# Two blocks: windowed attention with convolution, routed experts, then gated mixing

A Trainium2 kernel in Tile, and a series of changes to it. Each change is traced through the code, then its result is given.

Python loops unroll two network blocks over 512 tokens of width 1024. The projections split each fp32 operand into `hi` and `lo` parts in F32R, and `mm3` accumulates three products of these parts in PSUM. SP streams weights into `wr` slots of pool `wp`, ACT and DVE split them ahead of use, PE multiplies, and ACT and DVE empty the PSUM banks. A `Filler` interleaves attention work with the projection chunks, and expert weights are loaded early into slots of pools `bp`, `bp2` and `wp`. The code runs under `manual_schedule`; Tile supplies the semaphores and gives a slot to a tile's first write once the slot's earlier owner is released.

## The inputs

The reference program's inputs, by name, type and shape:

~~~text
x: float32 [1, 512, 1024]
c: float32 [1, 1024]
ctx: float32 [1, 256, 1024]
c_ctx: float32 [1024]
w_mod: float32 [1, 1024, 6144]
b_mod: float32 [1, 6144]
norm1_g: float32 [1, 1024]
w_in: float32 [1, 1024, 6656]
attn_sink: float32 [1, 4, 4]
conv_w: float32 [1, 3, 1024]
w_proj_attn: float32 [1, 1024, 1024]
w_proj_conv: float32 [1, 1024, 1024]
w_out: float32 [1, 1024, 1024]
norm2_g: float32 [1, 1024]
w_router: float32 [1, 1024, 16]
w_exp_gate: float32 [1, 16, 1024, 1024]
w_exp_up: float32 [1, 16, 1024, 1024]
w_exp_down: float32 [1, 16, 1024, 1024]
final_norm_g: float32 [1024]
p_2: float32 [1, 1, 512, 256]
norm_g_2: float32 [1, 1024]
w_in_2: float32 [1, 1024, 8192]
b_in_2: float32 [1, 8192]
a_ln_g_2: float32 [1, 1024]
a_ln_b_2: float32 [1, 1024]
a_ws_2: float32 [1, 8, 128, 128]
a_bs_2: float32 [1, 8, 128]
b_conv_w_2: float32 [1, 31, 1024]
b_conv_b_2: float32 [1, 1024]
b_gn_g_2: float32 [1, 1024]
b_gn_b_2: float32 [1, 1024]
w_pa_2: float32 [1, 1024, 1024]
w_pb_2: float32 [1, 1024, 1024]
w_out_2: float32 [1, 1024, 1024]
ple_norm_g_2: float32 [1, 1024]
w_ple_gate_2: float32 [1, 1024, 1024]
w_ple_2: float32 [1, 256, 1024]
final_g_2: float32 [1024]
~~~

## The kernel

This version passes the check below. Parts that the changes do not touch are left out, as marked.

~~~python
from contextlib import ExitStack
import numpy as np
import concourse.bass as bass
import concourse.tile as tile
from concourse import mybir
from concourse._compat import with_exitstack
F32 = mybir.dt.float32
F32R = mybir.dt.float32r
AF = mybir.ActivationFunctionType
OP = mybir.AluOpType
PSUM = bass.MemoryType.PSUM
T, D, L, HD, NE, CAP = 512, 1024, 256, 64, 16, 64
KT = D // 128
NT = T // 128
NEG = -1e30
def _layout(*parts):
    out, off = {}, 0
    for name, n in parts:
        out[name] = slice(off, off + n)
        off += n
    out["total"] = off
    return out
CL = _layout(("ident", 128), ("sel", 2), ("iota", 64),
             ("cos", NT * HD), ("sin", NT * HD), ("mask", 896), ("cmask", 128))
def _constants():
    c = np.zeros((128, CL["total"]), np.float32)
    p = np.arange(128)
    c[:, CL["ident"]] = np.eye(128, dtype=np.float32)
    for i in range(2):
        c[:, CL["sel"].start + i] = (p % 32 == i)
    t = np.arange(T)
    inv = np.float32(10000.0) ** (-np.arange(16, dtype=np.float32) / np.float32(16))
    ar = (t // 64).astype(np.float32)[:, None] * inv[None]
    ac = (t % 64).astype(np.float32)[:, None] * inv[None]
    ang = np.concatenate([ar, ar, ac, ac], -1)
    sgn = np.where((np.arange(64) % 32) < 16, np.float32(-1), np.float32(1))
    c[:, CL["cos"]] = np.cos(ang).reshape(NT, 128, 64).transpose(1, 0, 2).reshape(128, -1)
    c[:, CL["sin"]] = (np.sin(ang) * sgn).reshape(NT, 128, 64).transpose(1, 0, 2).reshape(128, -1)
    q, k = p[:, None], p[None, :]
    prev = np.where(k >= q, 0.0, NEG).astype(np.float32)
    nxt = np.where(k <= q, 0.0, NEG).astype(np.float32)
    z = np.zeros((128, 128), np.float32)
    z2 = np.zeros((128, 256), np.float32)
    c[:, CL["mask"]] = np.concatenate([z2, prev, z, nxt, z2], 1)
    c[:, CL["cmask"]] = ((q // 64) >= (k // 64))
    c[:, CL["iota"]] = np.arange(1, 65)[None]
    return c
@with_exitstack
def tile_two_blocks(ctx: ExitStack, tc: tile.TileContext, a, out, dbg=None):
    nc = tc.nc
    dbg = dbg or {}
    ACT, DVE, PE, POOL, SP = nc.scalar, nc.vector, nc.tensor, nc.gpsimd, nc.sync
    ctx.enter_context(tc.manual_schedule())
    cp = ctx.enter_context(tc.tile_pool(name="cp", bufs=1))
    bp = ctx.enter_context(tc.tile_pool(name="bp", bufs=10))
    wp = ctx.enter_context(tc.tile_pool(name="wp", bufs=2))
    def big(name, shape, dt=F32):
        return bp.tile([128] + shape, dt, name=name, tag="B")
    def flat(name):
        v = a[name]
        if len(v.shape) > 1:
            names = " ".join(f"d{i}" for i in range(len(v.shape)))
            v = v.rearrange(f"{names} -> ({names})")
        return v
    def rows(name):
        v = flat(name)
        return v.rearrange("(r p) -> r p", p=128), v.shape[0] // 128
    def brow(name, off, n):
        return bass.AP(tensor=a[name].tensor, offset=a[name].offset + off, ap=[[0, 128], [1, n]])
    def dump(name, src):
        if name in dbg:
            SP.dma_start(out=dbg[name], in_=src)
    kvp = ExitStack()
    pe_ = ExitStack()
    ep = pe_.enter_context(tc.tile_pool(name="ep", bufs=6))
    pa = ExitStack()
    psA = pa.enter_context(tc.tile_pool(name="psA", bufs=6, space=PSUM))
    cur = {"ps": psA}
    def bank(name="pb", shape=(512,), dt=F32):
        return cur["ps"].tile([128] + list(shape), dt, name=name, tag="b")
    def bank2(name="s2"):
        return cur["ps"].tile([128, 1024], F32, name=name, tag="s2", bufs=1)
    nc0 = CL["cos"].start
    cst = cp.tile([128, nc0], F32, name="cst")
    ACT.dma_start(out=cst, in_=a["consts"][:, 0:nc0])
    def C(name):
        s = CL[name]
        return cst[:, s] if s.stop <= nc0 else cst2[:, s.start - nc0:s.stop - nc0]
    ident = C("ident")
    vc = ep.tile([16, 128], F32, name="vc", tag="vc", bufs=1)
    for i, n in enumerate(("c", "c_ctx")):
        ACT.dma_start(out=vc[8 * i:8 * i + 8], in_=rows(n)[0])
    x_d = a["x"][0].rearrange("(t p) d -> p t d", p=128)
    xb = [big(f"x{i}", [2, D]) for i in range(2)]
    cb = big("ctx", [2, D])
    for i in range(2):
        SP.dma_start(out=xb[i], in_=x_d[:, 2 * i:2 * i + 2])
    SP.dma_start(out=cb, in_=a["ctx"][0].rearrange("(t p) d -> p t d", p=128))
    groups = [["norm1_g", "b_mod", "conv_w", "norm2_g", "b_conv_b_2", "b_gn_g_2", "b_gn_b_2",
               "final_norm_g", "norm_g_2"],
# ... lines 101 to 120 left out
    def mod_load(n):
        ws = []
        for half in range(2):
            w = ep.tile([128, 4, 512], F32, name="wm", tag="wm")
            SP.dma_start(out=w, in_=w_mod[half * 512:half * 512 + 512, n * 512:n * 512 + 512]
                         .rearrange("(k p) n -> p k n", p=128))
            ws.append(w)
        return ws
    mws = {n: mod_load(n) for n in (0, 2, 1)}
    DVE.memset(vt[3], 0.0)
    cols = [cp.tile([128, 128], F32, name=f"cols{gi}") for gi in range(4)]
    def column(name, i, n=1):
        gi, r = col[name]
        return cols[gi][:, r + i:r + i + n]
    def ctap(tap, ct):
        r = tap * 8 + ct
        gi, r = (1, used[1] + r) if r < c1 else ((2, r - c1) if r < c1 + 128 else (3, r - c1 - 128))
        return cols[gi][:, r:r + 1]
    def brows(tag, name, off=0, n=D, q=None):
        t_ = gp.tile([128, n], F32, name=tag + name, tag=tag)
        (q or POOL).dma_start(out=t_, in_=brow(name, off, n))
        return t_
    mhalf = cp.tile([128, 1], F32, name="mhalf")
    DVE.memset(mhalf, -0.5)
    def power(dst):
        POOL.tensor_tensor(dst, dst, mhalf.to_broadcast(list(dst.shape)), op=OP.pow)
    def rstd(dst, src, n, eps):
        DVE.tensor_scalar(dst, src, 1.0 / n, eps, op0=OP.mult, op1=OP.add)
        power(dst)
    class Weights:
        def __init__(self, specs, allocs=None):
            self.allocs = {} if allocs is None else allocs
            self.specs, self.raw, self.parts = specs, {}, {}
            self.nd = self.ns = 0
        def load(self, upto):
            while self.nd <= min(upto, len(self.specs) - 1):
                w, c0 = self.specs[self.nd][:2]
                k = w.shape[0] // 128
                raw = wp.tile([128, k, 256], F32, name="wr", tag="wr")
                SP.dma_start(out=raw, in_=w[:, c0:c0 + 256].rearrange("(k p) n -> p k n", p=128))
                self.raw[self.nd] = raw
                self.nd += 1
        def begin(self):
            while True:
# ... lines 165 to 167 left out
                kind = (self.specs[i] + (None,))[2]
                raw = self.raw.pop(i)
                if kind != "raw":
                    break
                self.parts[i] = raw
            sh = list(raw.shape[1:])
            if kind in self.allocs:
                hi, lo = self.allocs[kind](sh)
            else:
                hi = wp.tile([128] + sh, F32R, name="wh", tag="wh")
                lo = wp.tile([128] + sh, F32R, name="wl", tag="wl")
            self.parts[i] = (hi, lo)
            self.load(i + 2)
            return raw, hi, lo
        def steps(self, i, n=4):
            if i < self.ns or i >= len(self.specs):
                return []
            st = []
            def step(j):
                if not st:
                    st.extend(self.begin())
                raw, hi, lo = st
                k = raw.shape[1] // n
                ks = slice(k * j, k * j + k)
                ACT.activation(hi[:, ks], raw[:, ks], AF.Copy)
                DVE.tensor_sub(lo[:, ks], raw[:, ks], hi[:, ks].bitcast(F32))
            return [lambda j=j: step(j) for j in range(n)]
        def split(self, upto):
            while self.ns <= min(upto, len(self.specs) - 1):
                for f in self.steps(self.ns):
                    f()
        def get(self, i):
            if i not in self.parts and self.specs[i][2:] == ("raw",):
                assert self.ns == i
                self.load(i)
                self.ns += 1
                return self.raw.pop(i)
            self.split(i)
            return self.parts.pop(i)
    class Split:
        def __init__(self, name, n, alloc=None, k=KT):
            alloc = alloc or big
            self.per = 2048 // n
            nb = -(-k // self.per)
            self.h = [alloc(f"{name}h{i}", [self.per, n], F32R) for i in range(nb)]
            self.l = [alloc(f"{name}l{i}", [self.per, n], F32R) for i in range(nb)]
        def hi(self, k, s=slice(None)):
            return self.h[k // self.per][:, k % self.per, s]
        def lo(self, k, s=slice(None)):
            return self.l[k // self.per][:, k % self.per, s]
        def put(self, k, src, s=slice(None)):
            ACT.activation(self.hi(k, s), src, AF.Copy)
            DVE.tensor_sub(self.lo(k, s), src, self.hi(k, s).bitcast(F32))
    def mm3(ps, ah, al, bh, bl, first, last):
        PE.matmul(ps, ah, bh, start=first, stop=False)
        PE.matmul(ps, ah, bl, start=False, stop=False)
        PE.matmul(ps, al, bh, start=False, stop=last)
    def gemm_ct(ps, w, m, xs, nk=KT):
        wh, wl = w
        ms = slice(m * 128, m * 128 + 128)
        for k in range(nk):
            mm3(ps, wh[:, k, ms], wl[:, k, ms], xs.hi(k), xs.lo(k), k == 0, k == nk - 1)
            yield
    def gemm_tc(ps, w, t, xs, nk=KT):
        wh, wl = w
        ts = slice(t * 128, t * 128 + 128)
        for k in range(nk):
            mm3(ps, xs.hi(k, ts), xs.lo(k, ts), wh[:, k], wl[:, k], k == 0, k == nk - 1)
            if k % 2:
                yield
    def run(gen):
        for _ in gen:
            pass
    RATE = 1.75
    class Filler:
        def __init__(self):
            self.q, self.late, self.acc = [], [], 0.0
        def add(self, gen):
            self.q.append(gen)
        def defer(self, steps, fn):
            self.late.append([steps, fn])
# ... lines 249 to 263 left out
        def share(self, rate):
            self.acc += rate
            n = int(self.acc)
            self.acc -= n
            self.fill(n)
        def flush(self):
            while self.late:
                self.late.pop(0)[1]()
        def drain(self):
            self.fill(1e9)
        def run(self, gen):
            for _ in gen:
                self.tick()
    F = Filler()
    p_ = bank()
    PE.transpose(p_[:, :16], vc, ident[:16, :16])
    sT = cp.tile([128, KT, 32], F32, name="sT")
    DVE.memset(sT, 0.0)
    ACT.activation(sT[:, :, 0:2], p_[:, :16].rearrange("p (i k) -> p k i", i=2), AF.Silu)
    modc = cp.tile([128, 48, 2], F32, name="modc")
    def put_cols(gi, n=128):
        p_ = bank()
        PE.transpose(p_[:, :n], vt[gi][:n], ident[:n, :n])
        ACT.activation(cols[gi][:, :n], p_[:, :n], AF.Copy)
    def mod_rows4(n, ws):
# ... lines 289 to 293 left out
        mr = ep.tile([128, 512], F32, name="mr", tag="mr", bufs=2)
        ACT.activation(mr, p_, AF.Copy)
        return mr
    def mod_cols(n, mr):
        p_ = bank()
        for j in range(4):
            PE.matmul(p_[:, 2 * j:2 * j + 2], mr[:, j * 128:j * 128 + 128], C("sel"), start=True, stop=True)
        DVE.tensor_add(modc[:, 4 * n:4 * n + 4, :], p_[:, 0:8].rearrange("p (a b) -> p a b", b=2),
                       column("b_mod", 4 * n, 4)[:, :, None].to_broadcast([128, 4, 2]))
    ss = cp.tile([128, 6], F32, name="ss")
    rs = cp.tile([128, 6], F32, name="rs")
    xt = [big(f"xt{i}", [4, 512]) for i in range(2)]
    ct_ = big("ctxT", [8, 256])
    def src6(t):
        return xb[t // 2][:, t % 2] if t < 4 else cb[:, t - 4]
# ... lines 309 to 315 left out
    specs = [(w_in, 1024), (w_in, 1280), (w_in, 0)]
    mods = [(w_mod, 2048 + 256 * i, "raw") for i in range(16)]
    specs.append(mods.pop(0))
    for g in range(4):
# ... lines 320 to 329 left out
    W = Weights(specs, wallocs)
    ci = [0]
    def nextw():
        i = ci[0]
        ci[0] += 1
        return i, W.get(i)
    W.load(0)
    mws[3] = mod_load(3)
    W.load(1)
    for d_, v in loads[2:]:
        SP.dma_start(out=d_, in_=v)
    cst2 = cp.tile([128, CL["cmask"].start - nc0], F32, name="cst2", tag="cst2")
    SP.dma_start(out=cst2, in_=a["consts"][:, nc0:CL["cmask"].start])
    sink = cp.tile([128, 16], F32, name="sink")
    SP.dma_start(out=sink, in_=brow("attn_sink", 0, 16))
    wr_ = cp.tile([128, KT, 16], F32, name="wr_")
    SP.dma_start(out=wr_, in_=a["w_router"][0].rearrange("(k p) e -> p k e", p=128))
    identr = cp.tile([128, 128], F32R, name="identr")
    DVE.tensor_copy(identr, ident)
    for k in range(KT):
        p_ = bank()
        for i in range(4):
            PE.transpose(p_[:, i * 128:i * 128 + 128], src6(i)[:, k * 128:k * 128 + 128], ident)
        if k % 2:
            ACT.activation(xt[k // 4][:, k % 4], p_, AF.Copy)
        else:
            DVE.tensor_copy(xt[k // 4][:, k % 4], p_)
    for k in range(0, KT, 2):
        p_ = bank("pb", (2, 256))
        for j in range(2):
            for i in range(2):
                PE.transpose(p_[:, j, i * 128:i * 128 + 128],
                             src6(4 + i)[:, (k + j) * 128:(k + j) * 128 + 128], ident)
        ACT.activation(ct_[:, k:k + 2], p_, AF.Copy)
    put_cols(0, 56)
    ga1 = cp.tile([128, 8, 2], F32, name="ga1")
    hc = Split("hc", 256)
    hx = Split("hx", 512)
    def gain1(k0):
        ks = slice(k0, k0 + 4)
        DVE.tensor_scalar(ga1[:, ks], modc[:, 8 + k0:12 + k0, :], 1.0, None, op0=OP.add)
        DVE.tensor_mul(ga1[:, ks], ga1[:, ks], column("norm1_g", k0, 4)[:, :, None].to_broadcast([128, 4, 2]))
    full = big("full", [4, 512])
    def modulated(dst, t_, k, i):
        sc, sh = ga1[:, k, i:i + 1], modc[:, k, i:i + 1]
        l = full[:, k % 4, 0:t_.shape[-1]]
        ACT.activation(dst.hi(k), t_, AF.Identity, bias=sh, scale=sc)
        DVE.tensor_scalar(l, t_, sc, sh, op0=OP.mult, op1=OP.add)
        DVE.tensor_sub(dst.lo(k), l, dst.hi(k).bitcast(F32))
    for q, n in enumerate((0, 2, 1, 3)):
        mr = mod_rows4(n, mws[n])
        mod_cols(n, mr)
        if q == 1:
            gain1(0)
            for k in range(4):
                modulated(hc, ct_[:, k], k, 1)
            W.split(0)
        if q == 2:
            for k in range(4):
# ... lines 389 to 396 left out
    kv = kvp.enter_context(tc.tile_pool(name="kv", bufs=1, reuse_waits="tile"))
    sp = pa.enter_context(tc.tile_pool(name="spA", bufs=2, reuse_waits="tile"))
    def rope(ps, t0):
        r = sp.tile([128, 2, 4, 64], F32, name="rope", tag="rope", bufs=1)
        s = sp.tile([128, 2, 4, 64], F32, name="ropes", tag="ropes", bufs=1)
# ... lines 402 to 413 left out
    kT = [kv.tile([128, 2, 768], F32R, name=f"kT{g}", tag=f"kT{g}") for g in range(4)]
    V = kv.tile([128, 6, 256], F32, name="V", tag="V")
    _, wk = nextw()
    _, wv = nextw()
    def k_gemm(part, t0, src):
# ... lines 419 to 422 left out
        if part == 2:
            kr = sp.tile([128, 2, 4, 64], F32, name="rope", tag="rope", bufs=1)
# ... lines 425 to 433 left out
    def v_gemm(part, t0, src):
        pv = bank("pv", (2, 256))
        for j in range(2):
            run(gemm_tc(pv[:, j], wv, t0 + j, src))
        ACT.activation(V[:, 2 * part:2 * part + 2, :], pv, AF.Copy)
# ... lines 439 to 463 left out
    sink8 = cp.tile([128, 16], F32, name="sink8")
# ... lines 465 to 469 left out
    def ahead(nxt, step):
        if nxt and step in (6, 8, 10, 12):
            nxt.pop(0)()
    def q_group(g):
# ... lines 474 to 487 left out
        for tp in range(2):
# ... lines 489 to 494 left out
            qst = sp.tile([128, 2, 4, 2, 64], F32R, name="qst", tag="qst", bufs=1)
            ACT.activation(qst[:, :, :, 0, :], qr, AF.Copy)
            DVE.tensor_sub(qst[:, :, :, 1, :], qr, qst[:, :, :, 0, :].bitcast(F32))
            F.defer(9, lambda tp=tp, qst=qst: q_T(tp, qst))
    def ct_chunk(xs, post, hooks=None):
        i, w = nextw()
        nxt = W.steps(i + 1)
# ... lines 502 to 510 left out
    def mod256(n, pool):
# ... lines 512 to 517 left out
        mr = pool.tile([128, 256], F32, name="mr", tag="mr", bufs=1)
# ... lines 519 to 529 left out
    def conv_posts(j):
        zt = []
        def post_u(m, p_):
            if not m:
                zt.append(sp.tile([128, 2, 514], F32, name="zs", tag="zs", bufs=1))
# ... lines 535 to 547 left out
        def post_b(m, p_):
            y = yT[(2 * j + m) // 4][:, (2 * j + m) % 4]
            DVE.tensor_mul(y, p_, y)
        return post_u, post_c, post_b
    class Block:
        def __init__(self, g, b):
# ... lines 554 to 557 left out
            if b == NT - 1:
                self.lo, self.co, self.s0, self.mask = 256, 0, 0, C("mask")[:, 0:512]
                self.keys = [4, 5] + kb
            else:
                self.lo, self.co, self.s0 = 512 - nl, 512, 512 - nl
                self.mask = C("mask")[:, 896 - n:]
                self.keys = kb + [4, 5]
            self.P = []
        def scores(self, i):
            g, kb, nl, n, lo, co = self.g, self.kb, self.nl, self.n, self.lo, self.co
            if not i:
                self.m4 = sp.tile([128, 4], F32, name="m4", tag="m4")
                self.sm = sp.tile([128, 4], F32, name="sm", tag="sm")
            m4, sm = self.m4, self.sm
            s2 = bank2()
            q = qTs[g][:, i, self.b * 128:self.b * 128 + 128]
            for z in range(2):
                PE.matmul(s2[:, lo:lo + nl], q, kT[g][:, z, kb[0] * 128:kb[0] * 128 + nl], start=(z == 0),
                          stop=(z == 1))
            for z in range(2):
                PE.matmul(s2[:, co:co + 256], q, kT[g][:, z, 512:768], start=(z == 0), stop=(z == 1))
            p_ = sp.tile([128, 640], F32, name="P", tag="P", bufs=8)
            self.P.append(p_)
            DVE.tensor_tensor_reduce(p_[:, :n], s2[:, self.s0:self.s0 + n], self.mask, 1.0,
                                     sink8[:, 4 * g + i:4 * g + i + 1], op0=OP.add, op1=OP.max,
                                     accum_out=m4[:, i:i + 1])
            DVE.tensor_scalar(m4[:, i:i + 1], m4[:, i:i + 1], -0.125, None, op0=OP.mult)
            ACT.activation(p_[:, :n], p_[:, :n], AF.Exp, bias=m4[:, i:i + 1], scale=0.125, accum_out=sm[:, i:i + 1])
        def normalize(self):
            g, sm = self.g, self.sm
            e4 = sp.tile([128, 4], F32, name="e4", tag="e4")
# ... lines 589 to 594 left out
        def values(self):
# ... lines 596 to 598 left out
            for kk in range(nk + 1):
                last = pt
                if kk < nk:
                    p_ = bank("pT", (4, 128))
                    for i in range(4):
                        PE.transpose(p_[:, i, :], self.P[i][:, kk * 128:kk * 128 + 128], ident)
                    pt = sp.tile([128, 2, 2, 128], F32, name="PT", tag="PT", bufs=2)
                    ACT.activation(pt, p_.rearrange("p (i h) q -> p i h q", h=2), AF.Copy)
# ... lines 607 to 614 left out
    def order():
        n = 1
        yield mod256(0, sp)
        for g in range(4):
            if g < 3:
                yield q_group(g + 1)
                yield mod256(n, sp)
                n += 1
            for post in conv_posts(g):
                yield ct_chunk(hx, post)
                if n < 16:
                    yield mod256(n, sp)
# ... lines 627 to 653 left out
    gp = ctx.enter_context(tc.tile_pool(name="gp", bufs=1, reuse_waits="tile"))
    pq2 = ExitStack()
    bp2 = pq2.enter_context(tc.tile_pool(name="bp2", bufs=6, reuse_waits="tile"))
    tp = pq2.enter_context(tc.tile_pool(name="tp", bufs=4, reuse_waits="tile"))
    pb = ExitStack()
    cur["ps"] = pb.enter_context(tc.tile_pool(name="psB", bufs=8, space=PSUM, reuse_waits="tile"))
    def big2(name, shape, dt=F32):
        return bp2.tile([128] + shape, dt, name=name, tag="B2")
    def tmp(name="t", shape=(512,), dt=F32):
        return tp.tile([128] + list(shape), dt, name=name, tag="t")
    one = gp.tile([128, 128], F32, name="one")
    DVE.memset(one, 1.0)
    def spread(dst, cols_, tmp_):
        for n in range(2):
            d_ = tmp_()
            DVE.tensor_mul(d_.rearrange("p (a b) -> p a b", b=128), ident[:, None, :].to_broadcast([128, 4, 128]),
                           cols_[:, 4 * n:4 * n + 4, None].to_broadcast([128, 4, 128]))
            p_ = bank()
            PE.matmul(p_, one, d_, start=True, stop=True)
            ACT.activation(dst[:, n * 512:n * 512 + 512], p_, AF.Copy)
    def gate_rows(tag, c):
        g_ = gp.tile([128, D], F32, name=tag, tag=tag)
        spread(g_, modc[:, c:c + 8, 0], tmp)
        return g_
# ... lines 678 to 680 left out
    def bigm(name, shape, dt):
        mg_.append(0)
        return (big2 if len(mg_) in (1, 3) else big)(name, shape, dt)
# ... lines 684 to 688 left out
    for j in range(4):
        sg = {}
        def gate(m, p_):
            sg[m] = tmp("sg")
            ACT.activation(sg[m], p_, AF.Sigmoid)
        def proj_a(m, p_):
            DVE.tensor_mul(sg[m], p_, sg[m])
            sg[m + 2] = sg[m]
        def proj_c(m, p_):
            DVE.tensor_mul(sg[m], p_, sg[m])
            DVE.tensor_add(sg[m], sg[m], sg[m + 2])
            mg.put(2 * j + m, sg[m])
        for q, (xs, post) in enumerate(((hx, gate), (os_, proj_a), (hx, gate), (ys_, proj_c))):
            hooks = {}
            if j == 0 and q == 0:
# ... lines 704 to 706 left out
            if q == 0 and j in (1, 2):
                hooks = {4: [lambda: grow.append(gate_rows("g1b" if j == 1 else "g2b", 16 if j == 1 else 40))]}
            if j == 3 and q == 3:
                i0 = ci[0] + 1
                hooks = {14: [lambda: W.split(i0 + 1)]}
            run(ct_chunk(xs, post, hooks))
    g1b, g2b = grow
    xr = [big(f"xr{i}", [2, D]) for i in range(2)]
    W.load(len(specs) - 2)
    for i in range(2):
        SP.dma_start(out=xr[i], in_=x_d[:, 2 * i:2 * i + 2])
    def xrow(t, s=slice(None)):
        return xr[t // 2][:, t % 2, s]
    def half(n):
        return slice(n * 512, n * 512 + 512)
    ga2 = cp.tile([128, 8], F32, name="ga2")
# ... lines 723 to 725 left out
    rb = cp.tile([128, 16], F32, name="rb")
    def router_prep():
        p_ = bank("pb", (16,))
        for k in range(KT):
            PE.matmul(p_, sh2[:, k:k + 1].to_broadcast([128, 128]), wr_[:, k], start=(k == 0), stop=(k == KT - 1))
        DVE.tensor_copy(rb, p_)
        DVE.tensor_mul(wr_, wr_, ga2[:, :, None].to_broadcast([128, KT, 16]))
    xnh = [big(f"xnh{i}", [2, D], F32R) for i in range(2)]
    xnl = [big(f"xnl{i}", [2, D], F32R) for i in range(2)]
    aff = gp.tile([128, NT, 32], F32, name="aff")
    DVE.memset(aff, 0.0)
    s1 = cp.tile([128, 4], F32, name="s1")
    sq1 = cp.tile([128, NT, 2], F32, name="sq1")
    lg = gp.tile([128, NT, 16], F32, name="lg")
    affT = tp.tile([32, 512], F32, name="affT", tag="t")
    def small(name, n):
        return cp.tile([128, n], F32, name=name, tag=name, bufs=2)
    def post_x1(t, n, c, p_):
        s_ = half(n) if c is None else slice(n * 512 + 256 * c, n * 512 + 256 * c + 256)
        pv = p_ if c is None else p_[:, 256 * c:256 * c + 256]
        t_ = tmp()[:, 0:512 if c is None else 256]
        DVE.tensor_mul(t_, pv, g1b[:, s_])
        DVE.tensor_add(xrow(t, s_), t_, xrow(t, s_))
    xTs = {}
    def half_T(t, n):
        p_ = bank("pT", (4, 128))
        for i in range(4):
            c = n * 512 + i * 128
            PE.transpose(p_[:, i], xrow(t, slice(c, c + 128)), ident)
        xTs[t] = tmp("xT", (4, 128))
        ACT.activation(xTs[t], p_, AF.Copy)
        ACT.activation(bank("jk"), xrow(t, half(n)), AF.Square, accum_out=sq1[:, t, n:n + 1])
        if n:
            DVE.tensor_add(s1[:, t:t + 1], sq1[:, t, 0:1], sq1[:, t, 1:2])
            rstd(s1[:, t:t + 1], s1[:, t:t + 1], D, 1e-6)
    def half_mm(t, n):
        pl = bank("pl", (16,))
        for i in range(4):
            PE.matmul(pl, xTs[t][:, i], wr_[:, 4 * n + i], start=(i == 0), stop=(i == 3))
        l = lg[:, t]
        if not n:
            DVE.tensor_copy(l, pl)
# ... lines 768 to 774 left out
        DVE.reciprocal(mx[:, 1:2], mx[:, 1:2])
        DVE.tensor_scalar(aff[:, t, :16], l, mx[:, 1:2], None, op0=OP.mult)
    def router_aff(t):
        pt = bank("pt", (128,))
        PE.transpose(pt[:32, :], aff[:, t], ident)
        DVE.tensor_copy(affT[:, t * 128:t * 128 + 128], pt[:32, :])
    def xparts(t):
        h, l = xnh[t // 2][:, t % 2], xnl[t // 2][:, t % 2]
        ACT.activation(h, xrow(t), AF.Copy, scale=s1[:, t:t + 1])
        DVE.scalar_tensor_tensor(l, xrow(t), s1[:, t:t + 1], h.bitcast(F32), op0=OP.mult, op1=OP.subtract)
    wmats = [a[n][0] for n in ("w_exp_gate", "w_exp_up", "w_exp_down")]
    elist = [(w, e, q) for p in range(8) for w in range(3) for q in range(4) for e in (2 * p, 2 * p + 1)]
    epools = {"B": bp, "B2": bp2, "wr": wp, "wh": wp, "wl": wp}
    etiles = []
    def eload(tags):
        for tag in tags.split():
            i = len(etiles)
            if i < len(elist):
                w, e, q = elist[i]
                t_ = epools[tag].tile([128, 2, D], F32, name="ew", tag=tag)
                SP.dma_start(out=t_, in_=wmats[w][e][256 * q:256 * q + 256].rearrange("(k p) n -> p k n", p=128))
                etiles.append((t_, tag))
    def gemm_x1(t, n, ws, hooks):
        p_ = bank()
        st = 0
        for c in range(2):
            for _ in gemm_tc(p_[:, c * 256:c * 256 + 256], ws[c], t, mg):
                for h in hooks.get(st, ()):
                    h()
                st += 1
            if t == NT - 1 and n:
                post_x1(t, n, c, p_)
        if not (t == NT - 1 and n):
            post_x1(t, n, None, p_)
    last = None
    for n in range(2):
        ws = [nextw()[1], nextw()[1]]
        for t in range(NT):
            hooks = {}
            if last:
                lt, ln = last
                hooks = {2: [lambda: half_T(lt, ln)], 5: [lambda: half_mm(lt, ln)]}
                if ln:
                    hooks[7] = [lambda: router_aff(lt), lambda: xparts(lt)]
            else:
                hooks = {0: [lambda: W.split(ci[0])], 3: [router_prep]}
            if n == 0 and t == 1:
                hooks[1] = [lambda: W.split(ci[0] + 1), lambda: eload("B B B2 B2 wr wl wh wr wh wl B2 B2 B2")]
            gemm_x1(t, n, ws, hooks)
            last = (t, n)
    half_T(NT - 1, 1)
    half_mm(NT - 1, 1)
    router_aff(NT - 1)
    pb.close()
    pc = ExitStack()
    psC = pc.enter_context(tc.tile_pool(name="psC", bufs=2, space=PSUM, reuse_waits="tile"))
    cur["ps"] = psC
    def bank3(name):
        return psC.tile([128, 2, 512], F32, name=name, tag="s2", bufs=3)
    work = tp.tile([32, 512], F32, name="work", tag="t")
    m8 = cp.tile([32, 8], F32, name="m8")
# ... lines 836 to 838 left out
        DVE.match_replace(out=work, in_to_replace=m8, in_values=src, imm_value=-1.0)
        src = work
    sel = tp.tile([32, 512], F32, name="sel", tag="t")
    DVE.tensor_scalar(sel, work, 0.0, None, op0=OP.is_lt)
    DVE.memset(affT, 1.0)
    DVE.tensor_tensor_scan(work, affT, sel, 0.0, op0=OP.mult, op1=OP.add)
    DVE.tensor_mul(work, work, sel)
    xparts(NT - 1)
    G = [big(f"G{i}", [2, NE, 64], F32R) for i in range(2)]
    post = gp.tile([128, NT, 32], F32, name="post")
    pt = bank("pt", (NT, 32))
    for t in range(NT):
        PE.transpose(pt[:, t], work[:, t * 128:t * 128 + 128], ident[:32, :32])
    DVE.tensor_copy(post, pt)
    def Gt(t):
        return G[t // 2][:, t % 2]
    def onehot(e0, n):
        for t in range(NT):
            DVE.tensor_tensor(Gt(t)[:, e0:e0 + n], C("iota")[:, None, :].to_broadcast([128, n, 64]),
                              post[:, t, e0:e0 + n, None].to_broadcast([128, n, 64]), op=OP.is_equal)
    onehot(0, 4)
    xe = [None] * 4
# ... lines 861 to 870 left out
    gt_ = cp.tile([128, 8], F32, name="gt_")
    def gates():
        p_ = bank("pg", (8, 32))
        for p in range(8):
            for t in range(NT):
                PE.matmul(p_[:, p], Gt(t)[:, 2 * p:2 * p + 2].rearrange("p e s -> p (e s)").bitcast(F32), aff[:, t],
                          start=(t == 0), stop=(t == NT - 1))
        pf = p_.rearrange("p a b -> p (a b)")
        DVE.tensor_copy(gt_[0:64], pf[0:64, 0:239:34])
        DVE.tensor_copy(gt_[64:128], pf[64:128, 1:240:34])
    GT = []
# ... lines 882 to 910 left out
    def combine(p):
        for t in range(NT):
            combine_tile(p, t)
    for p in range(8):
        i0 = 24 * p
        def xlhs(k, e):
            c = 128 * (p % 2) + 64 * e
            return xe[p // 2][:, k, c:c + 64]
# ... lines 919 to 934 left out
        for n in range(2):
            p_ = bank("pg", (4, 128))
            for i in range(4):
                c = n * 512 + i * 128
                PE.transpose(p_[:, i], hb[:, 0, c:c + 128], ident)
            d_ = hb[:, 1, n * 512:n * 512 + 512].rearrange("p (a b) -> p a b", b=128)
            if n:
                DVE.tensor_copy(d_, p_)
            else:
                ACT.activation(d_, p_, AF.Copy)
        if p == 5:
            fng = gp.tile([128, D], F32, name="fng", tag="g1b")
            cst3 = cp.tile([128, CL["cmask"].start - nc0], F32, name="cst3", tag="cst2")
            g12 = small("g12", 8)
            spread(fng, column("final_norm_g", 0, 8), tmp)
            DVE.tensor_mul(g12, column("final_norm_g", 0, 8), column("norm_g_2", 0, 8))
            spread(cst3[:, 0:D], g12, tmp)
        if p == 7:
            rows2 = big("rows2", [2, D])
            spread(rows2[:, 1], column("b_in_2", 8, 8), tmp)
            DVE.tensor_mul(rows2[:, 0], fng, fng)
        py = bank3("py")
        pair_gemm(py, i0 + 16, lambda k, e: hb[:, 1, k * 128 + 64 * e:k * 128 + 64 * e + 64])
        ybuf[p] = (big2 if p < 7 else big)("yb", [2, D], F32R)
        for n in range(2):
# ... lines 960 to 964 left out
        if p == 0:
            gather(3)
            slots_T()
            eload("B B B B")
    pc.close()
    pq2.close()
    cv = ctx.enter_context(tc.tile_pool(name="cv", bufs=9, reuse_waits="tile"))
    bp3 = ctx.enter_context(tc.tile_pool(name="bp3", bufs=4, reuse_waits="tile"))
    tq = ctx.enter_context(tc.tile_pool(name="tq", bufs=3, reuse_waits="tile"))
    cur["ps"] = ctx.enter_context(tc.tile_pool(name="psD", bufs=8, space=PSUM, reuse_waits="tile"))
    def big3(name, shape, dt=F32):
        return bp3.tile([128] + shape, dt, name=name, tag="B3")
    def tm(name="t", shape=(512,)):
        return tq.tile([128] + list(shape), F32, name=name, tag="t")
# ... lines 979 to 993 left out
    W = Weights(specs, {"mx": lambda sh: (big3("wxh", sh, F32R), big("wxl", sh, F32R))})
    ci[0] = 0
    praw = wp.tile([128, NT, 256], F32, name="praw", tag="wh")
    SP.dma_start(out=praw, in_=a["p_2"][0, 0].rearrange("(t p) k -> p t k", p=128))
    wpl = wp.tile([128, 2, D], F32, name="wpl", tag="wr")
    SP.dma_start(out=wpl, in_=a["w_ple_2"][0].rearrange("(k p) n -> p k n", p=128))
    W.load(1)
    gg = cst3[:, 0:D]
    cmat, strip = cst3[:, D:D + 128], cst3[:, D + 128:D + 192]
    bvb = rows2[:, 1]
    def put_T(dst, t, row):
        for n in range(2):
            p_ = bank("pT", (4, 128))
            for i in range(4):
                c = n * 512 + i * 128
                PE.transpose(p_[:, i], row[:, c:c + 128], ident)
            ts = slice(t * 128, t * 128 + 128)
            ACT.activation(dst.h[n][:, :, ts], p_, AF.Copy)
            DVE.tensor_sub(dst.l[n][:, :, ts], p_, dst.h[n][:, :, ts].bitcast(F32))
    st = gp.tile([128, NT, 4, 6], F32, name="st")
    mv = cp.tile([128, NT, 2], F32, name="mv")
    v = [big(f"v{i}", [2, D]) for i in range(2)]
    def v_chunk(j):
        i, w = nextw()
        nxt = W.steps(i + 1)
        for tp_ in range(2):
            p_ = bank("pv", (2, 256))
            for jj in range(2):
                for s, _ in enumerate(gemm_tc(p_[:, jj], w, 2 * tp_ + jj, h2)):
                    ahead(nxt, 8 * tp_ + 4 * jj + s)
                    yield
            d_ = v[tp_][:, :, 256 * j:256 * j + 256]
            DVE.tensor_add(d_, p_, bvb[:, 256 * j:256 * j + 256][:, None, :].to_broadcast([128, 2, 256]))
            ACT.activation(d_, d_, AF.Gelu_apprx_tanh)
            for jj in range(2):
                DVE.bn_stats(st[:, 2 * tp_ + jj, j], v[tp_][:, jj, 256 * j:256 * j + 256])
    h2 = Split("h2", 512)
    ae = cp.tile([128, NT, 2], F32, name="ae")
    sqx = {}
    def x2_tile(t):
        combine_tile(7, t)
        sqx[t] = big3("sqx", [D])
        ACT.activation(sqx[t], xrow(t), AF.Square, accum_out=ae[:, t, 0:1])
# ... lines 1037 to 1044 left out
    def h2_row(t):
        hrs[t] = big3("hr", [D])
        DVE.scalar_tensor_tensor(hrs[t], xrow(t), ae[:, t, 1:2], gg, op0=OP.mult, op1=OP.mult)
    def xf_row(t):
        DVE.scalar_tensor_tensor(xrow(t), xrow(t), ae[:, t, 0:1], fng, op0=OP.mult, op1=OP.mult)
    dp = ctx.enter_context(tc.tile_pool(name="dp", bufs=1, space=bass.MemoryType.DRAM))
    pw_d = dp.tile([128, NT, D], F32, name="pw_d")
# ... lines 1052 to 1055 left out
    def pw_prep():
        ACT.activation(psp[:, 0], praw, AF.Copy)
        POOL.tensor_tensor(psp[:, 1], praw, psp[:, 0].bitcast(F32), op=OP.subtract)
        ACT.activation(wph, wpl, AF.Copy)
        POOL.tensor_tensor(wpo, wpl, wph.bitcast(F32), op=OP.subtract)
# ... lines 1061 to 1078 left out
    def vsteps(n):
        for _ in range(n):
            next(gv, None)
# ... lines 1082 to 1106 left out
    put_T(h2, 3, hrs[3])
    pw_tile(3)
    for t in range(NT):
        xf_row(t)
    run(gv)
    wsb = big3("wsb", [2, 8, 128])
    POOL.dma_start(out=wsb[:, 0], in_=a["a_ws_2"][0].rearrange("g i j -> i g j"))
    POOL.dma_start(out=wsb[:, 1].rearrange("p a b -> p (a b)"), in_=brow("a_bs_2", 0, D))
    wsT = big3("wsT", [2, 8, 128])
    cmk = cst3[:, D + 192:D + 320]
    POOL.dma_start(out=cmk, in_=a["consts"][:, CL["cmask"]])
    def spatial_prep():
        DVE.tensor_mul(wsb[:, 0], wsb[:, 0], cmk[:, None, :].to_broadcast([128, 8, 128]))
        for n in range(2):
            p_ = bank("pT", (4, 128))
            for g in range(4):
                PE.transpose(p_[:, g], wsb[:, 0, 4 * n + g], ident)
            DVE.tensor_copy(wsT[:, 0, 4 * n:4 * n + 4], p_)
            p2 = bank("pT", (4, 128))
            PE.matmul(p2, one, wsT[:, 0, 4 * n:4 * n + 4], start=True, stop=True)
            for g in range(4):
                DVE.scalar_tensor_tensor(wsT[:, 1, 4 * n + g], p2[:, g], column("a_ln_b_2", 4 * n + g),
                                         wsb[:, 1, 4 * n + g], op0=OP.mult, op1=OP.add)
    BG = []
    def bg(n):
        while n > 0 and BG:
            BG.pop(0)()
            n -= 1
    bgf = [0.0]
    def run_bg(gen, rate):
        for _ in gen:
            bgf[0] += rate
            k = int(bgf[0])
            bgf[0] -= k
            bg(k)
# ... lines 1142 to 1144 left out
    DVE.memset(strip[:, 31:32], 1.0 / 128)
    DVE.tensor_scalar(cmat, ident, -1.0 / 128, None, op0=OP.add)
    def conv_tap(ct, k):
        def f():
            if k == 0:
                co[ct] = cv.tile([128, 512], F32, name="co", tag="cv")
# ... lines 1151 to 1155 left out
    def gn_center(ct):
        p_ = bank()
        PE.matmul(p_, cmat, co[ct], start=True, stop=True)
        sq = tm("sq")
        ACT.activation(sq, p_, AF.Square)
        ACT.activation(co[ct], p_, AF.Copy)
        sqs[ct] = sq
    sqs = {}
    def gn_var(ct):
        PE.matmul(pvar[:32], strip[:, 31 - ct:63 - ct], sqs.pop(ct), start=(ct == 0), stop=(ct == 7))
# ... lines 1166 to 1172 left out
    for j in range(4):
        sg = {}
        def post_g(m, p_):
            sg[m] = tm("sg")
            ACT.activation(sg[m], p_, AF.Sigmoid, bias=column("b_in_2", (AG0 // 128) + 2 * j + m))
        def post_ab(m, p_):
            ct = 2 * j + m
            cin[ct] = cv.tile([128, 542], F32, name="cin", tag="cv")
# ... lines 1181 to 1192 left out
    vr = cp.tile([128, NT], F32, name="vr")
# ... lines 1194 to 1197 left out
    def mix(names):
        n = [0]
        def f(name, shape, dt=F32):
            n[0] += 1
            return (big3 if names[n[0] - 1] else big)(name, shape, dt)
        return f
# ... lines 1204 to 1206 left out
        def post_u(m, p_):
            ct = 2 * j + m
            ACT.activation(ug[:, ct % 4], p_, AF.Gelu_apprx_tanh, bias=column("b_in_2", ct))
# ... lines 1210 to 1220 left out
        def post_z(m, p_):
            ct = 2 * j + m
            t_ = tm()
            ACT.activation(t_, p_, AF.Silu, bias=column("b_in_2", (ZA0 // 128) + ct))
            DVE.tensor_mul(t_, t_, ug[:, ct % 4])
            ya.put(ct, t_)
# ... lines 1227 to 1230 left out
        def post_ga(m, p_):
            ct = 2 * j + m
            ACT.activation(ma[ct // 4][:, ct % 4], p_, AF.Sigmoid, bias=column("b_in_2", (GA0 // 128) + ct))
        def post_pa(m, p_):
            ct = 2 * j + m
            DVE.tensor_mul(ma[ct // 4][:, ct % 4], p_, ma[ct // 4][:, ct % 4])
# ... lines 1237 to 1240 left out
        def post_gb(m, p_):
            ct = 2 * j + m
            ACT.activation(gb[ct // 4][:, ct % 4], p_, AF.Sigmoid, bias=column("b_in_2", (GB0 // 128) + ct))
        run_bg(ct_chunk(h2, post_gb), 0.7)
    bg(10000)
    def gn_last():
        gn_center(7)
        gn_var(7)
    rv = cv.tile([32, 512], F32, name="rv", tag="cv")
    def gn_rstd():
        DVE.tensor_scalar(rv, pvar[:32], 1e-5, None, op0=OP.add)
        ACT.activation(rv, rv, AF.Sqrt)
        DVE.reciprocal(rv, rv)
    yb = Split("yb", 512, mix((1, 1, 0, 0)))
    for j in range(4):
        def hn(m):
            ct = 2 * j + m
            pr = bank("pr")
            PE.matmul(pr, ident[0:32, ct:ct + 1].to_broadcast([32, 128]), rv, start=True, stop=True)
            DVE.tensor_mul(co[ct], pr, co[ct])
            ACT.activation(co[ct], co[ct], AF.Silu, bias=column("b_gn_b_2", ct), scale=column("b_gn_g_2", ct))
# ... lines 1262 to 1273 left out
        def post_pb(m, p_):
            ct = 2 * j + m
            g_ = gb[ct // 4][:, ct % 4]
            DVE.tensor_mul(g_, p_, g_)
            DVE.tensor_add(g_, g_, ma[ct // 4][:, ct % 4])
            m2.put(ct, g_)
# ... lines 1280 to 1286 left out
    sq2 = cp.tile([128, NT, 2], F32, name="sq2", tag="sq2")
    sq3 = cp.tile([128, NT, 2], F32, name="sq3", tag="sq3")
    rr = small("rr", NT)
    x4h = {}
    def gemm_n(xs, n, t, ws):
        p_ = bank()
        for c in range(2):
            yield from gemm_tc(p_[:, c * 256:c * 256 + 256], ws[c], t, xs)
        yield p_
    def take2():
        i0 = ci[0]
        ci[0] += 2
        ws = [W.get(i0), W.get(i0 + 1)]
        W.load(i0 + 3)
        return ws
    x3r = {}
    def norm3(t):
# ... lines 1304 to 1306 left out
        x3r[t] = [cv.tile([128, 512], F32, name="x3r", tag="cv") for _ in range(2)]
# ... lines 1308 to 1317 left out
    def post_x3(t, n, p_):
        DVE.tensor_add(xrow(t, half(n)), p_, xrow(t, half(n)))
        ACT.activation(tm("jk"), xrow(t, half(n)), AF.Square, accum_out=sq2[:, t, n:n + 1])
# ... lines 1321 to 1348 left out
    def post_x4(t, n, p_):
        t_ = tm()
        ACT.activation(t_, p_, AF.Sigmoid)
        DVE.tensor_mul(t_, pwt[t // 2][:, t % 2, half(n)], t_)
        DVE.tensor_add(xrow(t, half(n)), t_, xrow(t, half(n)))
        ACT.activation(tm("jk"), xrow(t, half(n)), AF.Square, accum_out=sq3[:, t, n:n + 1])
# ... lines 1355 to 1376 left out
_INS = ['x', 'c', 'ctx', 'c_ctx', 'w_mod', 'b_mod', 'norm1_g', 'w_in', 'attn_sink', 'conv_w', 'w_proj_attn',
# ... lines 1378 to 1381 left out
def kernel(**inputs):
# ... lines 1383 to 1387 left out
    aps = {n: nc.dram_tensor(n, v.shape, mybir.dt.from_np(v.dtype), kind="ExternalInput").ap()
           for n, v in arrays.items()}
    out = nc.dram_tensor("out", (1, T, D), F32, kind="ExternalOutput").ap()
# ... lines 1391 to 1395 left out
~~~

## The check

Each version is built for the chip and then run in the instruction-level simulator with its race detector on. The run must end, and the outputs must be finite and agree with the reference within bounds. A version can fail by a data race (a PSUM bank conflict among them), a semaphore race, a deadlock, NaN or inf, wrong values, a read of memory that it has not written, or a refusal by the build. The simulator fills memory that was never written with NaN and refuses most reads of bytes that still belong to an earlier tile. Tile gives a tile its slot at its first write; tiles of one tag take their slots in the order in which the code first writes them, while other ready work may be reordered; a deadlock over slots is found when the kernel is built.

## Change 1, to the kernel above

~~~diff
--- before.py
+++ after.py
@@ -174,8 +174,8 @@
             if kind in self.allocs:
                 hi, lo = self.allocs[kind](sh)
             else:
-                hi = wp.tile([128] + sh, F32R, name="wh", tag="wh")
-                lo = wp.tile([128] + sh, F32R, name="wl", tag="wl")
+                hi = wp.tile([128] + sh, F32R, name="wh", tag="wh", bufs=2)
+                lo = raw.bitcast(F32R)
             self.parts[i] = (hi, lo)
             self.load(i + 2)
             return raw, hi, lo
@@ -338,8 +338,8 @@
     W.load(1)
     for d_, v in loads[2:]:
         SP.dma_start(out=d_, in_=v)
-    cst2 = cp.tile([128, CL["cmask"].start - nc0], F32, name="cst2", tag="cst2")
-    SP.dma_start(out=cst2, in_=a["consts"][:, nc0:CL["cmask"].start])
+    cst2 = cp.tile([128, CL["total"] - nc0], F32, name="cst2", tag="cst2")
+    SP.dma_start(out=cst2, in_=a["consts"][:, nc0:])
     sink = cp.tile([128, 16], F32, name="sink")
     SP.dma_start(out=sink, in_=brow("attn_sink", 0, 16))
     wr_ = cp.tile([128, KT, 16], F32, name="wr_")
~~~

The change writes a weight's low part over its `raw` tile instead of a `wl` tile where `allocs` does not place it, states `bufs=2` for `wh`, and widens `cst2` to include the `cmask` columns. Two things are to be checked: whether every `wr` slot is released by its matmuls without needing a split that waits for a later load, and whether `hi` has taken its copy of `raw` before `DVE.tensor_sub` overwrites it.

`mm3` reads `lo` at every k, so with `lo = raw.bitcast(F32R)` a weight keeps its `wr` slot until its chunk's last matmul. Pool `wp` has 2 such slots. `order()` puts a `mod256` between weight chunks, and its "raw" tile keeps a slot until that `mod256` reads it. While chunk i runs, raw i and raw i+1 hold both slots. `begin` moves raw i+1 into `parts` and goes on to weight i+2, whose load waits on SP for a slot.

`ahead` issues that split during chunk i. ACT's copy waits for the load, and `DVE.tensor_sub` waits for `hi`. Both queues are strict FIFO, as the Trainium skill's PSUM page states. A `scores` call issued next fills the only `s2` slot, and its `DVE.tensor_tensor_reduce` stands behind the subtraction. The following `scores` matmul waits for `s2`, with the rest of chunk i behind it on PE. Raw i is never released, so the load never starts.

At the second place, `DVE.tensor_sub` reads `hi` and therefore follows ACT's copy.

Verdict: it deadlocks.

Result: the version deadlocked.

~~~text
DeadlockException: Deadlock detected!
Tile wr_896 (needed by I-897, InstDMACopy from kernel.py::160) is waiting for a slot of tag 'wr' (without tag= or offset=, a tile's tag is its name) of pool 'wp' (bufs=2); all of that tag's slots are held by wr_783, wr_894.
Tile s2_1116 (needed by I-1117, InstMatmult from kernel.py::575) is waiting for a slot of tag 's2' (without tag= or offset=, a tile's tag is its name) of pool 'psA' (bufs=1); all of that tag's slots are held by s2_1075.
If the tiles on a line above must be live at the same time, raise bufs= for their tag or give some of them another tag.
  line 1391, in kernel: with tile.TileContext(nc) as tc:
~~~

## Change 2, to the kernel above

This one passes the check and is taken as given; some later changes start from it.

~~~diff
--- before.py
+++ after.py
@@ -20,8 +20,8 @@
         off += n
     out["total"] = off
     return out
-CL = _layout(("ident", 128), ("sel", 2), ("iota", 64),
-             ("cos", NT * HD), ("sin", NT * HD), ("mask", 896), ("cmask", 128))
+CL = _layout(("ident", 128), ("sel", 2), ("cmask", 128), ("iota", 64),
+             ("cos", NT * HD), ("sin", NT * HD), ("mask", 896))
 def _constants():
     c = np.zeros((128, CL["total"]), np.float32)
     p = np.arange(128)
@@ -87,7 +87,7 @@
         s = CL[name]
         return cst[:, s] if s.stop <= nc0 else cst2[:, s.start - nc0:s.stop - nc0]
     ident = C("ident")
-    vc = ep.tile([16, 128], F32, name="vc", tag="vc", bufs=1)
+    vc = cp.tile([16, 128], F32, name="vc")
     for i, n in enumerate(("c", "c_ctx")):
         ACT.dma_start(out=vc[8 * i:8 * i + 8], in_=rows(n)[0])
     x_d = a["x"][0].rearrange("(t p) d -> p t d", p=128)
@@ -338,8 +338,8 @@
     W.load(1)
     for d_, v in loads[2:]:
         SP.dma_start(out=d_, in_=v)
-    cst2 = cp.tile([128, CL["cmask"].start - nc0], F32, name="cst2", tag="cst2")
-    SP.dma_start(out=cst2, in_=a["consts"][:, nc0:CL["cmask"].start])
+    cst2 = cp.tile([128, CL["total"] - nc0], F32, name="cst2", tag="cst2")
+    SP.dma_start(out=cst2, in_=a["consts"][:, nc0:])
     sink = cp.tile([128, 16], F32, name="sink")
     SP.dma_start(out=sink, in_=brow("attn_sink", 0, 16))
     wr_ = cp.tile([128, KT, 16], F32, name="wr_")
@@ -576,7 +576,7 @@
                           stop=(z == 1))
             for z in range(2):
                 PE.matmul(s2[:, co:co + 256], q, kT[g][:, z, 512:768], start=(z == 0), stop=(z == 1))
-            p_ = sp.tile([128, 640], F32, name="P", tag="P", bufs=8)
+            p_ = sp.tile([128, 640], F32, name="P", tag="P", bufs=7)
             self.P.append(p_)
             DVE.tensor_tensor_reduce(p_[:, :n], s2[:, self.s0:self.s0 + n], self.mask, 1.0,
                                      sink8[:, 4 * g + i:4 * g + i + 1], op0=OP.add, op1=OP.max,
@@ -732,7 +732,7 @@
         DVE.tensor_mul(wr_, wr_, ga2[:, :, None].to_broadcast([128, KT, 16]))
     xnh = [big(f"xnh{i}", [2, D], F32R) for i in range(2)]
     xnl = [big(f"xnl{i}", [2, D], F32R) for i in range(2)]
-    aff = gp.tile([128, NT, 32], F32, name="aff")
+    aff = cp.tile([128, NT, 32], F32, name="aff")
     DVE.memset(aff, 0.0)
     s1 = cp.tile([128, 4], F32, name="s1")
     sq1 = cp.tile([128, NT, 2], F32, name="sq1")
@@ -845,7 +845,7 @@
     DVE.tensor_mul(work, work, sel)
     xparts(NT - 1)
     G = [big(f"G{i}", [2, NE, 64], F32R) for i in range(2)]
-    post = gp.tile([128, NT, 32], F32, name="post")
+    post = cp.tile([128, NT, 32], F32, name="post")
     pt = bank("pt", (NT, 32))
     for t in range(NT):
         PE.transpose(pt[:, t], work[:, t * 128:t * 128 + 128], ident[:32, :32])
@@ -944,7 +944,7 @@
                 ACT.activation(d_, p_, AF.Copy)
         if p == 5:
             fng = gp.tile([128, D], F32, name="fng", tag="g1b")
-            cst3 = cp.tile([128, CL["cmask"].start - nc0], F32, name="cst3", tag="cst2")
+            cst3 = cp.tile([128, CL["total"] - nc0], F32, name="cst3", tag="cst2")
             g12 = small("g12", 8)
             spread(fng, column("final_norm_g", 0, 8), tmp)
             DVE.tensor_mul(g12, column("final_norm_g", 0, 8), column("norm_g_2", 0, 8))
@@ -1010,7 +1010,7 @@
             ts = slice(t * 128, t * 128 + 128)
             ACT.activation(dst.h[n][:, :, ts], p_, AF.Copy)
             DVE.tensor_sub(dst.l[n][:, :, ts], p_, dst.h[n][:, :, ts].bitcast(F32))
-    st = gp.tile([128, NT, 4, 6], F32, name="st")
+    st = cp.tile([128, NT, 4, 6], F32, name="st")
     mv = cp.tile([128, NT, 2], F32, name="mv")
     v = [big(f"v{i}", [2, D]) for i in range(2)]
     def v_chunk(j):
@@ -1113,10 +1113,8 @@
     POOL.dma_start(out=wsb[:, 0], in_=a["a_ws_2"][0].rearrange("g i j -> i g j"))
     POOL.dma_start(out=wsb[:, 1].rearrange("p a b -> p (a b)"), in_=brow("a_bs_2", 0, D))
     wsT = big3("wsT", [2, 8, 128])
-    cmk = cst3[:, D + 192:D + 320]
-    POOL.dma_start(out=cmk, in_=a["consts"][:, CL["cmask"]])
     def spatial_prep():
-        DVE.tensor_mul(wsb[:, 0], wsb[:, 0], cmk[:, None, :].to_broadcast([128, 8, 128]))
+        DVE.tensor_mul(wsb[:, 0], wsb[:, 0], C("cmask")[:, None, :].to_broadcast([128, 8, 128]))
         for n in range(2):
             p_ = bank("pT", (4, 128))
             for g in range(4):
~~~

## Change 3, on top of change 2

~~~diff
--- before.py
+++ after.py
@@ -736,7 +736,7 @@
     DVE.memset(aff, 0.0)
     s1 = cp.tile([128, 4], F32, name="s1")
     sq1 = cp.tile([128, NT, 2], F32, name="sq1")
-    lg = gp.tile([128, NT, 16], F32, name="lg")
+    lg = cp.tile([128, NT, 16], F32, name="lg")
     affT = tp.tile([32, 512], F32, name="affT", tag="t")
     def small(name, n):
         return cp.tile([128, n], F32, name=name, tag=name, bufs=2)
@@ -1010,7 +1010,7 @@
             ts = slice(t * 128, t * 128 + 128)
             ACT.activation(dst.h[n][:, :, ts], p_, AF.Copy)
             DVE.tensor_sub(dst.l[n][:, :, ts], p_, dst.h[n][:, :, ts].bitcast(F32))
-    st = cp.tile([128, NT, 4, 6], F32, name="st")
+    st = gp.tile([128, NT, 4, 6], F32, name="st")
     mv = cp.tile([128, NT, 2], F32, name="mv")
     v = [big(f"v{i}", [2, D]) for i in range(2)]
     def v_chunk(j):
@@ -1113,8 +1113,10 @@
     POOL.dma_start(out=wsb[:, 0], in_=a["a_ws_2"][0].rearrange("g i j -> i g j"))
     POOL.dma_start(out=wsb[:, 1].rearrange("p a b -> p (a b)"), in_=brow("a_bs_2", 0, D))
     wsT = big3("wsT", [2, 8, 128])
+    cmk = cst3[:, D + 192:D + 320]
+    POOL.dma_start(out=cmk, in_=a["consts"][:, CL["cmask"]])
     def spatial_prep():
-        DVE.tensor_mul(wsb[:, 0], wsb[:, 0], C("cmask")[:, None, :].to_broadcast([128, 8, 128]))
+        DVE.tensor_mul(wsb[:, 0], wsb[:, 0], cmk[:, None, :].to_broadcast([128, 8, 128]))
         for n in range(2):
             p_ = bank("pT", (4, 128))
             for g in range(4):
~~~

The change moves `lg` to `cp`, returns `st` to `gp`, and again loads the causal mask late into `cmk`, a slice of `cst3`, for `spatial_prep`. Two things are to be checked: whether `cp` and `gp` with their new contents fit beside the pools open in each phase, and whether `cmk` lies inside `cst3`, clear of `gg`, `cmat` and `strip`, and receives the `cmask` columns.

`lg` is `[128, NT, 16]` in F32, 256 B per partition, and `st` is `[128, NT, 4, 6]`, 384 B. `cp` therefore loses 128 B and `gp` gains 128 B. `kv` and `spA` are opened before `gp` exists, so the attention phase needs 128 B less than in the version it starts from. From the opening of `gp` on, both pools stay open to the end, and their sum is unchanged beside `bp2` and `tp` and beside `cv`, `bp3` and `tq`. Every phase fits.

In this layout `cmask` is columns 130:258, `nc0` is 322 and the total is 1730, so `cst3` has 1408 columns. `gg` takes 0:1024, `cmat` 1024:1152, `strip` 1152:1216 and `cmk` 1216:1344, which are disjoint and inside the tile. The DMA reads `a["consts"][:, CL["cmask"]]`, 128 columns into 128. It is issued before `spatial_prep` is defined, and the `DVE.tensor_mul` there reads `cmk`, so Tile makes it wait for the DMA's completion.

Verdict: it passes the check.

Result: the version passed the check.

## Change 4, on top of change 2

~~~diff
--- before.py
+++ after.py
@@ -736,7 +736,7 @@
     DVE.memset(aff, 0.0)
     s1 = cp.tile([128, 4], F32, name="s1")
     sq1 = cp.tile([128, NT, 2], F32, name="sq1")
-    lg = gp.tile([128, NT, 16], F32, name="lg")
+    lg = cp.tile([128, NT, 16], F32, name="lg")
     affT = tp.tile([32, 512], F32, name="affT", tag="t")
     def small(name, n):
         return cp.tile([128, n], F32, name=name, tag=name, bufs=2)
~~~

The change allocates the router logits tile `lg` from `cp` instead of `gp`, leaving its shape and uses as they were. Two things are to be checked: whether `cp`, open for the whole kernel, still fits in SBUF beside the attention-phase pools with `lg` added, and whether the smaller `gp` leaves later tiles and pools at addresses whose earlier owners have been released.

`lg` takes 256 B per partition. In the attention phase `kv` holds four `kT` tiles and `V`, 6,144 B each: 30,720 B. `spA` holds seven `P` of 2,560 B, two `PT` of 2,048, `qst` 4,096, `rope` and `ropes` 2,048 each, `zs` 4,128 with padding, `mr` 1,024 and 192 for `m4`, `sm` and `e4`: 35,552 B. With `lg` that is 66,528 B beside the old `cp`, `bp` and `wp`. In the version it starts from, the last phase already fits `gp` (`one`, `g1b`, `g2b`, `lg`: 8,960 B), nine `cv` of 2,176, four `B3` of 8,192 and three `t` of 2,048 beside the same three pools: 67,456 B. The attention phase needs less, so it fits.

`gp` gives up what `cp` gains, so phases holding both keep their total. `lg` has its own tag and a single tile in `cp`. Where a later pool reuses bytes of a closed one, every access to the earlier tiles is already traced. The first write waits for their releases, which point only backwards in code order and close no circle.

Verdict: it passes the check.

Result: the version passed the check.

## Change 5, on top of change 4

~~~diff
--- before.py
+++ after.py
@@ -20,8 +20,8 @@
         off += n
     out["total"] = off
     return out
-CL = _layout(("ident", 128), ("sel", 2), ("cmask", 128), ("iota", 64),
-             ("cos", NT * HD), ("sin", NT * HD), ("mask", 896))
+CL = _layout(("ident", 128), ("sel", 2), ("iota", 64),
+             ("cos", NT * HD), ("sin", NT * HD), ("mask", 896), ("cmask", 128))
 def _constants():
     c = np.zeros((128, CL["total"]), np.float32)
     p = np.arange(128)
~~~

The change moves `cmask` back to the end of the constants layout, so that `C("cmask")` resolves to a slice of `cst2` rather than `cst`. Two things are to be checked: whether the columns loaded into `cst` and `cst2` match the offsets `C` computes from the new `nc0`, and whether `cst2` still owns its slot when `spatial_prep` reads it, given that `cst3` shares tag `cst2`.

The layout becomes `ident` 0:128, `sel` to 130, `iota` to 194, `cos` to 450, `sin` to 706, `mask` to 1602 and `cmask` to 1730, with `nc0` 194. `cst` loads 0:194 and `cst2` loads 194:1730, 1536 columns. `C` subtracts 194, so `C("cmask")` is `cst2` columns 1408:1536, and the offsets match.

The `DVE.tensor_mul` in `spatial_prep` is now a late reader of `cst2`. `cst3` has the same tag in `cp`, whose `bufs` is 1, so its first write waits for that read. That write is the `ACT.activation` of `spread(cst3[:, 0:D], g12, tmp)` at `p == 5`. But `gg` is `cst3[:, 0:D]`, and `h2_row` reads it on DVE. `put_T(h2, 3, hrs[3])` uses the result before `spatial_prep` is even defined, so on DVE's in-order queue `h2_row` comes first.

The circle is closed: `cst3` waits for `spatial_prep`, which stands behind `h2_row`, which waits for `cst3`. With ACT stopped in pair 5, the PSUM banks it must empty stay held, PE stops, and later expert loads wait for `B` slots that no matmul frees.

Verdict: it deadlocks.

Result: the version deadlocked.

~~~text
DeadlockException: Deadlock detected!
Tile cst3_7414 (needed by I-7431, InstActivation from kernel.py::673) is waiting for a slot of tag 'cst2' of pool 'cp' (bufs=1); all of that tag's slots are held by cst2_161.
Tile ew_7590 (needed by I-7591, InstDMACopy from kernel.py::795) is waiting for a slot of tag 'B' of pool 'bp' (bufs=10); all of that tag's slots are held by GT1_6389, ew_7470, ew_7472, ew_7482, ew_7484, ew_7530, ew_7540, ew_7588, xr0_5147, xr1_5148.
If the tiles on a line above must be live at the same time, raise bufs= for their tag or give some of them another tag.
  line 1389, in kernel: with tile.TileContext(nc) as tc:
~~~
